# A change to a kernel

A Trainium2 kernel in raw Bass. Each change is traced through the code before it is run; then its result is given, and at the end why.

## The inputs

From the reference program:

~~~python
D_MODEL = 1024
BATCH = 1
SEQ = 256
DEPTH = 1
N_META = 16
S5_GROUP = 16
S5_GROUPS = 32
S5_WIDTH = S5_GROUP * S5_GROUPS
S5_STATE = 64
DT_MIN = 0.001
DT_MAX = 0.1
HG_HEADS = 4
HG_HEAD_DIM = 128
HG_WIDTH = HG_HEADS * HG_HEAD_DIM
CHUNK = 64
N_BRANCH = 2
IN_WIDTH = S5_WIDTH + 4 * HG_WIDTH + N_BRANCH * D_MODEL
IN_SPLITS = (S5_WIDTH, S5_WIDTH + HG_WIDTH, S5_WIDTH + 2 * HG_WIDTH,
             S5_WIDTH + 3 * HG_WIDTH, S5_WIDTH + 4 * HG_WIDTH)
N_EXPERTS = 32
TOP_K = 4
D_EXPERT = D_MODEL
SWIGLU_ALPHA = 1.702
SWIGLU_LIMIT = 7.0
MOE_BLOCK = 256
EPS = 1e-6
kernel_name = "hybrid_s5_hgrn2_moe_meta"
~~~

The reference program's inputs, by name, type and shape:

~~~text
x: float32 [1, 256, 1024]
meta_tokens: float32 [16, 1024]
norm1_gain: float32 [1, 1024]
w_in: float32 [1, 1024, 4608]
s5_lambda_re: float32 [1, 32, 64]
s5_lambda_im: float32 [1, 32, 64]
s5_log_dt: float32 [1, 32]
s5_b_re: float32 [1, 32, 64, 16]
s5_b_im: float32 [1, 32, 64, 16]
s5_c_re: float32 [1, 32, 16, 64]
s5_c_im: float32 [1, 32, 16, 64]
s5_d: float32 [1, 32, 16]
s5_w_glu: float32 [1, 512, 512]
hgrn_lb_logits: float32 [2, 512]
hgrn_norm_gain: float32 [1, 512]
w_branch_s5: float32 [1, 512, 1024]
w_branch_hgrn: float32 [1, 512, 1024]
w_out: float32 [1, 1024, 1024]
norm2_gain: float32 [1, 1024]
w_router: float32 [1, 1024, 32]
b_router: float32 [1, 32]
w_gate_up: float32 [1, 32, 1024, 2048]
b_gate_up: float32 [1, 32, 2048]
w_down: float32 [1, 32, 1024, 1024]
b_down: float32 [1, 32, 1024]
final_norm_gain: float32 [1024]
~~~

## The kernel

This version passes the check below. Parts that the changes do not touch are left out, as marked.

~~~python
from contextlib import ExitStack
import numpy as np
import concourse.bass as bass
from concourse import mybir
F32 = mybir.dt.float32
I32 = mybir.dt.int32
U32 = mybir.dt.uint32
ALU = mybir.AluOpType
ACT = mybir.ActivationFunctionType
AX = mybir.AxisListType.X
P = 128
META, SEQ = 16, 256
TOK = META + SEQ
D = 1024
KD = D // P
W5 = 512
KW = W5 // P
HEADS = 4
STATES = 32 * 64
ST = STATES // P
TT = SEQ // P
E = 32
TOPK = 4
SLOTS = 64
EXTRA = 16
ITEMS = E + EXTRA
PIECES = 12
PC = 2048
EPS = 1e-6
# ... lines 30 to 34 left out
C_ID, C_TRI, C_MASK = 0, P, 2 * P
C_T = C_MASK + len(LEVELS) * 64
C_IE = C_T + TOK
# ... lines 38 to 60 left out
def build(nc, a, out):
    with ExitStack() as ctx:
# ... lines 63 to 69 left out
        xnT = sb("xnT", [P, KD, TOK])
        uT = sb("uT", [P, KW, TOK])
        v_a = sb("v_a", [P, TT, W5])
        v_m = sb("v_m", [META, W5])
        ogT = sb("ogT", [P, KW, SEQ])
        gates = sb("gates", [P, 2 * KD, SEQ])
        w_mix = sb("w_mix", [P, 10240])
        ones = sb("ones", [P, P])
        prow = sb("prow", [32, P])
        pcol = sb("pcol", [P, 32])
# ... lines 80 to 85 stand in the diff
        idx = sb("idx", [1, ITEMS + 2], I32)
        def at(t, lo, *dims):
# ... lines 88 to 95 left out
        ident = cst[:, C_ID:C_ID + P]
        tri = cst[:, C_TRI:C_TRI + P]
        steps = cst[:, C_T:C_T + TOK]
        iota_e = cst[:, C_IE:C_IE + E]
# ... lines 100 to 104 left out
        xmn = ringf[0:META, 4 * PC:4 * PC + D]
        xm = ringf[0:META, 4 * PC + 1024:4 * PC + 1024 + D]
        s5r = at(ringf[0:ST], 4 * PC + 2112, 8, P)
# ... lines 108 to 128 left out
        xs = at(ringf, H0 + 4096, D)
        xs2 = at(ringf, H0 + 5120, D)
        junk = at(ringf, H0 + 6144, 976)
        M0 = B0
        y5 = at(ringf, M0, KW, SEQ)
# ... lines 134 to 143 left out
        qe = at(ringf, M0 + 3072, 1024)
# ... lines 145 to 150 left out
        o2 = at(ringf, M0 + 7232, 1024)
        yh = at(ringf, M0 + 8256, KW, SEQ)
        orn = at(ringf, M0 + 6208, 1024)
        w_out = at(ringf, 0, KD, D)
        mrg = xnT
        w_glu = at(w_mix, 0, KW, W5)
        w_b5 = at(w_mix, 2048, KW, D)
        w_bh = at(w_mix, 6144, KW, D)
        x2 = at(w_mix, 0, TT, D)
        x2T = at(w_mix, 2048, KD, SEQ)
# ... lines 161 to 165 left out
        ysl = at(w_mix, 6656, 512)
        ctr = at(w_mix, 7168, SEQ)
        pick = at(w_mix, 7424, TT, SLOTS)
        pickw = at(w_mix, 7552, TT, 2, SLOTS)
        ohb = at(w_mix, 7808, SLOTS)
        wrt = at(w_mix, 9472, KD, E)
# ... lines 172 to 178 stand in the diff
        mx = [rout[:, 320 + 8 * t:328 + 8 * t] for t in range(TT)]
        nmx = [rout[:, 336 + t:337 + t] for t in range(TT)]
        den = [rout[:, 338 + t:339 + t] for t in range(TT)]
        ixf = [rout[:, 340 + 4 * t:344 + 4 * t] for t in range(TT)]
        cnt, cx, first = (rout[0:E, 348 + j:349 + j] for j in range(3))
        neg = rout[0:E, 352:352 + P]
        oh = rout[0:E, 480:480 + ITEMS]
        ohc = rout[0:E, 528:528 + ITEMS]
        j3 = rout[0:E, 576:624]
        slT = rout[0:E, 640:640 + SEQ]
        wtT = rout[0:E, 896:896 + SEQ]
# ... lines 190 to 196 stand in the diff
                    bz_ready b_turned b_laid c_turned c_laid
                    proj proj_free bu bu_free ph rounded sines scanned xs5 y_add ysum ydone
                    gelu_in gelu_sig g5_ready glu_mm glu_sig f_sig q_sig og_sig f_ready logf
                    kq_ready decay_in decay_out level_in level_mm level_used diag_mm
                    eb_in eb_out kh_in kh_exp kh_ready kh_turned khT_ready st_mm st0_ready st1_ready stot_ready
# ... lines 202 to 208 stand in the diff
            s[n] = sem(n)
        landed = [sem(f"landed{i}") for i in range(PIECES)]
        x_d = a["x"].rearrange("b (t p) d -> p (b t) d", p=P)
# ... lines 212 to 214 left out
        GROUPS = [0, 2, 1, 3, 4, 5, 6, 7, 8]
        NG = len(GROUPS)
        def expert_piece(q, e, i):
            if i < KD:
                src = gu_d[:, bass.ds(e * KD + i, 1), :]
                dst = ring[:, i:i + 1, :]
            else:
                src = dn_d[:, bass.ds(e * KD + 2 * (i - KD), 2), :]
                dst = ring[:, i, :].rearrange("p (a n) -> p a n", a=2)
            q.dma_start(dst, src).then_inc(landed[i], 16)
# ... lines 225 to 231 stand in the diff
                    used += 3 if GROUPS[n - 2] == 3 else 4
                    sp.wait_ge(s["proj"], used)
                g = GROUPS[n]
                sp.dma_start(win[n % 2], win_d[:, :, g * 512:(g + 1) * 512]).then_inc(s["win%d" % (n % 2)], 16)
                if n == 2:
                    sp.dma_start(w_glu, a["s5_w_glu"].rearrange("l (k p) n -> p (l k) n", p=P)).then_inc(s["glu_w"], 16)
                if n == 4:
                    sp.dma_start(w_b5, a["w_branch_s5"].rearrange("l (k p) n -> p (l k) n", p=P)).then_inc(s["branch5_w"], 16)
                if n == 5:
                    sp.dma_start(w_bh, a["w_branch_hgrn"].rearrange("l (k p) n -> p (l k) n", p=P)).then_inc(s["branchh_w"], 16)
# ... lines 242 to 255 stand in the diff
            sp.wait_ge(s["idx_ready"], 1)
            n_items = sp.value_load(idx[0:1, ITEMS:ITEMS + 1], min_val=E, max_val=ITEMS - 1)
            with sp.Fori(1, n_items) as w:
                e = sp.value_load(idx[0:1, bass.ds(w, 1)], min_val=0, max_val=E - 1)
# ... lines 260 to 267 stand in the diff
        def _(pool):
            nc.gpsimd.memset(ones[:, :], 1.0).then_inc(s["ones_set"], 1)
# ... lines 270 to 276 stand in the diff
            n_ach = [0]
            def link(ins):
                n_ach[0] += 1
                ins.then_inc(s["ach"], 1)
                act.wait_ge(s["ach"], n_ach[0])
# ... lines 282 to 294 stand in the diff
            act.dma_start(bre, a["s5_b_re"].rearrange("l (i g) p h -> (g p) (l i) h", g=2)).then_inc(s["bload"], 16)
# ... lines 296 to 301 stand in the diff
            f(s5r[:, 4, :], s5r[:, 2, :], ACT.Exp).then_inc(s["s5r_exp"], 1)
# ... lines 303 to 313 stand in the diff
                f(turns, steps, ACT.Identity, scale=s5c[:, 1, i:i + 1]).then_inc(s["ph"], 1)
            def sines_of(i):
# ... lines 316 to 318 left out
                f(sinT[i % 2], frac[i % 2], ACT.Sin, scale=-TWO_PI)
# ... lines 320 to 322 left out
                f(cosT[i % 2], absf, ACT.Sin, scale=-TWO_PI, bias=zero_c[:, 1:2]).then_inc(s["sines"], 1)
            n_proj = [0]
            def proj_copy(dst, rows=P):
                n = n_proj[0]
# ... lines 327 to 339 stand in the diff
            def next_proj():
                d = dsts.pop(0)
                proj_copy(*d) if isinstance(d, tuple) else proj_copy(d)
            for i in range(ST):
                if i + 1 < ST:
# ... lines 345 to 349 left out
            f(yt, yt, ACT.Sigmoid, scale=GELU_C).then_inc(s["gelu_sig"], 1)
            act.wait_ge(s["acol"], 1)
            f(small[:, 20:24], small[:, 16:20], ACT.Sigmoid, scale=-1.0).then_inc(s["acol"], 1)
# ... lines 353 to 362 left out
            f(yt, ogT[:, :, :], ACT.Sigmoid).then_inc(s["og_sig"], 1)
# ... lines 364 to 373 left out
                f(dec, dec, ACT.Exp).then_inc(s["decay_out"], 1)
                next_proj()
# ... lines 376 to 384 stand in the diff
            for t in range(TT):
                f(ex[t], lg[t], ACT.Exp, bias=nmx[t]).then_inc(s["exped"], 1)
            act.wait_ge(s["idx_ready"], 1)
            n_items = act.value_load(idx[0:1, ITEMS:ITEMS + 1], min_val=E, max_val=ITEMS - 1)
            def combine_parts(w):
                act.wait_ge(s["ct_mm"], w + 1)
                f(ctr, ps[5][:, 0:SEQ], ACT.Copy).then_inc(s["ct_ready"], 1)
            with act.Fori(0, n_items) as w:
                combine_parts(w)
                act.wait_ge(s["gate_in"], w + 1)
                f(sgm, gt, ACT.Sigmoid, scale=1.702).then_inc(s["gate_sg"], 1)
                act.wait_ge(s["piece_used"], (w + 1) * PIECES)
                f(ysl, ps[4][:, :], ACT.Copy).then_inc(s["ysl_ready"], 1)
# ... lines 398 to 401 left out
        def _(pe):
            def mm(o, l, r, start, stop):
                return nc.tensor.matmul(o, l, r, start=start, stop=stop, skip_group_check=True)
            def tr(o, i, n=P):
                return nc.tensor.transpose(o, i, ident[0:n, 0:n])
            pe.wait_ge(s["consts"], 16)
            pe.wait_ge(s["ones_set"], 1)
            pe.wait_ge(s["rows"], 80)
            tr(ps[6][:, 0:32], prow[:, :], 32).then_inc(s["rows_turned"], 1)
            for t in range(TT):
                pe.wait_ge(s["xs_ready"], t + 1)
                for k in range(KD):
                    last = tr(ps[2 * t + k // 4][:, (k % 4) * P:(k % 4 + 1) * P], (xs, xs2)[t][:, k * P:(k + 1) * P])
                last.then_inc(s["turned_x"], 1)
            pe.wait_ge(s["xs_ready"], 3)
# ... lines 417 to 426 stand in the diff
                if m == 0:
                    pe.wait_ge(s["win%d" % (n % 2)], 16 * (n // 2 + 1))
                q = n_proj[0]
                n_proj[0] += 1
                if q >= 2:
                    pe.wait_ge(s["proj_free"], q - 1)
                for k in range(KD):
                    if g == 3:
                        lo, hi = ((META, META + P), (META + P, TOK), (0, META))[m]
                        last = mm(ps[q % 2][0:hi - lo, :], xnT[:, k, lo:hi], win[n % 2][:, k, :], k == 0, k == KD - 1)
                    else:
                        lo = 0 if g in (0, 2) else META
                        last = mm(ps[q % 2][:, 0:TOK - lo], win[n % 2][:, k, m * P:(m + 1) * P], xnT[:, k, lo:TOK],
                                  k == 0, k == KD - 1)
                last.then_inc(s["proj"], 1)
            def bu(i):
# ... lines 443 to 445 left out
                for c in range(2):
                    last = mm(ps[2 + 2 * (i % 2) + c][:, 0:TOK], blk[r:r + 32, c, i // 4, :], uT[r:r + 32, i // 4, :], True, True)
                last.then_inc(s["bu"], 1)
            def y_of(i):
                pe.wait_ge(s["xs5"], i + 1)
                r, t = 32 * (i % 4), i // 4
                o = ps[6 + t // 2][r:r + 32, (t % 2) * SEQ:(t % 2 + 1) * SEQ]
# ... lines 453 to 460 stand in the diff
                    last = tr(ps[2 + c][:, t * P:(t + 1) * P], bz[:, c, t, :])
            last.then_inc(s["b_turned"], 1)
            for c in range(2):
                for t in range(4):
                    last = tr(ps[4 + c][:, t * P:(t + 1) * P], cz[:, c, t, :])
# ... lines 466 to 468 left out
            pe.wait_ge(s["proj_free"], 4)
# ... lines 470 to 479 left out
            pe.wait_ge(s["glu_w"], 16)
# ... lines 481 to 499 left out
            for n, m in enumerate(LEVELS):
                pe.wait_ge(s["level_in"], n + 1)
                if n >= 2:
                    pe.wait_ge(s["level_used"], n - 1)
# ... lines 504 to 521 left out
            for h in range(HEADS):
                for c in range(TT):
                    j = 2 * h + c
                    o = ps[4 + j // 4][:, (j % 4) * P:(j % 4 + 1) * P]
# ... lines 526 to 580 stand in the diff
            last.then_inc(s["tr_mm"], 1)
            pe.wait_ge(s["cnt_ready"], 1)
            mm(ps[2][0:E, 1:2], tri[0:E, 0:E], cx, True, True)
            mm(ps[2][0:1, 2:3], ones[0:E, 0:1], cx, True, True).then_inc(s["start_mm"], 1)
            pe.wait_ge(s["oh_ready"], 1)
            for t in range(TT):
                o = ps[4 + t]
                mm(o[:, 0:ITEMS], slT[:, t * P:(t + 1) * P], oh, True, False)
                mm(o[:, 0:ITEMS], neg, ohc, False, True)
# ... lines 590 to 601 stand in the diff
                    pe.wait_ge(s["xg_ready"], w)
                for k in range(KD):
                    for t in range(TT):
                        last = mm(ps[2][:, k * SLOTS:(k + 1) * SLOTS], x2[:, t, k * P:(k + 1) * P], pick[:, t, :],
                                  k == 0 and t == 0, t == TT - 1)
                last.then_inc(s["gathered"], 1)
            def turn_last(w1):
                pe.wait_ge(s["w_pickw"], w1)
                pe.wait_ge(s["added1"], w1)
# ... lines 611 to 613 left out
            def add_last(w):
                pe.wait_ge(s["ct_ready"], w + 1)
                pe.wait_ge(s["ysl_ready"], w + 1)
# ... lines 617 to 626 left out
            with pe.Fori(0, n_items) as w:
                turn_last(pe.snap(w + 1))
                pe.wait_ge(s["xg_ready"], w + 1)
                pe.wait_ge(s["h_done"], w + 1)
                pe.wait_ge(s["ohb_ready"], w + 1)
# ... lines 632 to 642 left out
                pe.wait_ge(s["h_done"], w + 2)
                for c in range(4):
                    last = tr(ps[3][:, c * P:(c + 1) * P], up[:, c * P:(c + 1) * P])
                last.then_inc(s["h_turned"], 1)
# ... lines 647 to 659 stand in the diff
            add_last(n_items)
        @block.vector
        def _(dve):
            n_dch = [0]
            V = nc.vector
            def link(ins):
                n_dch[0] += 1
                ins.then_inc(s["dch"], 1)
                dve.wait_ge(s["dch"], n_dch[0])
            def tt(o, i0, i1, op):
                return V.tensor_tensor(out=o, in0=i0, in1=i1, op=op)
            def ts(o, i, s1, s2, op0, op1=None):
                return V.tensor_scalar(o, i, s1, s2, op0, op1) if op1 is not None else V.tensor_scalar(o, i, s1, None, op0)
            def stt(o, i0, sc, i1, op0, op1):
                return V.scalar_tensor_tensor(out=o, in0=i0, scalar=sc, in1=i1, op0=op0, op1=op1)
            def wide(col, n):
# ... lines 676 to 682 stand in the diff
            dve.wait_ge(s["s5r_exp"], 1)
            tt(R2(2), R2(0), dt2, MU).then_inc(s["s5r_v"], 1)
            link(tt(R2(3), R2(1), dt2, MU))
            link(ts(R(6), R(3), float(1 / (2 * np.pi)), MAGIC, MU, AD))
            link(ts(R(6), R(6), MAGIC, None, SU))
# ... lines 688 to 693 left out
            ts(R(5), R(5), -0.5, None, ALU.max).then_inc(s["s5r_ang"], 1)
# ... lines 695 to 710 left out
            tt(q2, R(6), R(0), MU)
# ... lines 712 to 743 stand in the diff
            dve.wait_ge(s["bload"], 32)
            dve.wait_ge(s["consts"], 16)
            cr, ci = wide(s5c[:, 2, :], 16), wide(s5c[:, 3, :], 16)
# ... lines 747 to 756 left out
            dve.wait_ge(s["cload"], 32)
# ... lines 758 to 761 left out
            def fraction(i):
# ... lines 763 to 766 left out
                stt(frac[i % 2], rnd, MAGIC, turns, SU, SU).then_inc(s["rounded"], 1)
# ... lines 768 to 804 left out
            dve.wait_ge(s["ysum"], ST)
# ... lines 806 to 811 left out
            tt(yt, yt, y5, MU).then_inc(s["gelu_in"], 1)
            tt(small[:, 16:20], pcol[:, 20:24], pcol[:, 16:20], SU).then_inc(s["acol"], 1)
            dve.wait_ge(s["gelu_sig"], 1)
            tt(g5, y5, yt, MU).then_inc(s["g5_ready"], 1)
# ... lines 816 to 826 left out
            tt(y5, g5, sg, MU).then_inc(s["y5_ready"], 1)
            V.tensor_copy(kc.rearrange("p (a n) -> p a n", a=KW), kT[:, :, META:TOK]).then_inc(s["kq_ready"], 1)
# ... lines 829 to 842 left out
            V.tensor_copy(bc.rearrange("p (a n) -> p a n", a=KW), bT[:, :, META:TOK]).then_inc(s["eb_in"], 1)
# ... lines 844 to 855 left out
            tt(kh, kh, kT[:, :, 0:META + P], MU).then_inc(s["kh_ready"], 1)
            dve.wait_ge(s["eb_out"], 1)
            tt(qe, eb, qT.rearrange("p a b -> p (a b)"), MU).then_inc(s["qe_ready"], 1)
# ... lines 859 to 865 left out
            def level_sum(n):
# ... lines 867 to 869 left out
                ins = tt(tmpl, ps[2 + n % 2][:, :].rearrange("p (a n) -> p a n", a=8), mk, MU)
                ins.then_inc(s["level_used"], 1)
                dve.wait_ge(s["level_used"], n + 1)
                so = stf.rearrange("p (c m) -> p c m", m=2 * m)[:, :, m:2 * m]
                ins = tt(so, so, tmpl.rearrange("p a b -> p (a b)").rearrange("p (c m) -> p c m", m=m), AD)
                if n == len(LEVELS) - 1:
                    ins.then_inc(s["stot_ready"], 1)
# ... lines 877 to 895 left out
            link(V.tensor_copy(st0, ps[6][:, :].rearrange("p (a n) -> p a n", a=4)))
# ... lines 897 to 930 stand in the diff
                dve.wait_ge(s["root_out"], 4 + t)
                link(V.reciprocal(small[:, 34 + t:35 + t], small[:, 32 + t:33 + t]))
                ts(x2[:, t, :], x[:, t, :], small[:, 34 + t:35 + t], None, MU).then_inc(s["x2_ready"], 1)
# ... lines 934 to 965 stand in the diff
                ins = stt(cx, cnt, float(SLOTS * j), cx, ALU.is_gt, AD)
                if j == 2:
                    link(ins)
            ins.then_inc(s["cnt_ready"], 1)
            V.memset(neg, -float(SLOTS))
# ... lines 971 to 982 left out
            V.tensor_copy(slT, ps[3][0:E, 0:SEQ])
            V.tensor_copy(wtT, ps[3][0:E, SEQ:2 * SEQ]).then_inc(s["oh_ready"], 1)
            dve.wait_ge(s["item_mm"], 1)
            V.tensor_copy(idx[0:1, 0:ITEMS], ps[6][0:1, 0:ITEMS]).then_inc(s["added0"], 1)
            ts(idx[0:1, ITEMS + 1:ITEMS + 2], ps[2][0:1, 2:3], float(E + 1), None, AD)
# ... lines 988 to 1004 stand in the diff
                return last
            def take_gathered(w):
                dve.wait_ge(s["gathered"], w + 1)
                tt(xgT, ps[2][:, :].rearrange("p (a n) -> p a n", a=KD), wide(gain2, SLOTS), MU).then_inc(s["xg_ready"], 1)
            def add_item(w, t):
# ... lines 1010 to 1012 left out
                last.then_inc(s[("added0", "added1")[t]], 1)
# ... lines 1014 to 1019 stand in the diff
            take_gathered(0)
            with dve.Fori(0, n_items) as w:
                picks(w + 1).then_inc(s["pick_ready"], 1)
                dve.wait_ge(s["piece_used"], w * PIECES + KD)
                ts(gt, ps[0][:, :], LIMIT, None, ALU.min).then_inc(s["gate_in"], 1)
                ts(up, ps[1][:, :], LIMIT, -LIMIT, ALU.min, ALU.max).then_inc(s["w_gate"], 1)
                dve.wait_ge(s["w_gate"], w + 1)
                stt(up, up, 1.0, gt, AD, MU).then_inc(s["w_up"], 1)
# ... lines 1028 to 1034 stand in the diff
                add_item(w, 1)
                dve.wait_ge(s["ct_mm"], w + 1)
                for t in range(TT):
                    for h in range(2):
                        last = ts(pickw[:, t, h, :], iota_s, islot[:, t, bass.ds(w, 1)], iwt[:, t, bass.ds(w, 1)],
# ... lines 1040 to 1045 stand in the diff
            dve.wait_ge(s["lastgain"], 16)
            for t in range(TT):
                link(V.tensor_tensor_reduce(x2[:, t, :], x[:, t, :], x[:, t, :], 1.0, 0.0, MU, AD, small[:, 40 + t:41 + t]))
                ts(small[:, 40 + t:41 + t], small[:, 40 + t:41 + t], 1.0 / D, EPS, MU, AD).then_inc(s["var_in"], 1)
                dve.wait_ge(s["root_out"], 6 + t)
                link(V.reciprocal(small[:, 42 + t:43 + t], small[:, 40 + t:41 + t]))
                stt(x2[:, t, :], x[:, t, :], small[:, 42 + t:43 + t], fgain, MU, MU).then_inc(s["w_last"], 1)
# ... lines 1053 to 1070 left out
~~~

## The check

Each version is built for the chip and then run in the instruction-level simulator with its race detector on. The run must end, and the outputs must be finite and agree with the reference within bounds. A version can fail by a data race, a semaphore race, a deadlock, NaN or inf, wrong values, a read of memory that it has not written, or a refusal by the build. The simulator fills memory that was never written with NaN and refuses most reads of bytes that still belong to an earlier tile. The race detector takes semaphore waits and drains, with what follows from them, as order. Queue order serves between TensorE's matmuls and transposes, except in the row-tile case below; on another engine it does not order a compute instruction's write after an earlier compute instruction's read, whatever the distance. It also counts as data races, when nothing orders them, two engines on one PSUM bank and 32-partition quadrant, reads included; two matmuls from different row tiles of one tiling mode into one bank and quadrant; and two Pool instructions in which different Q7 cores both read or both write the same 16 partitions, the cores being counted from each operand's start partition. A wait on an engine's compute instruction covers its earlier compute instructions. Most reads of SBUF or PSUM bytes last written under another tensor's name are refused, padding included.

## Change 1, to the kernel above

~~~diff
--- before.py
+++ after.py
@@ -80,6 +80,7 @@
         s5c = sb("s5c", [P, 4, ST])
         blk = sb("blk", [P, 4, 4, P])
         small = sb("small", [P, 64])
+        rms = small[:, 48:64]
         zero_c = sb("zero_c", [P, 4])
         rout = sb("rout", [P, 1400])
         ix = sb("ix", [P, TT, 8], U32)
@@ -172,7 +173,7 @@
         brt = w_mix[0:1, 9728:9728 + E]
         gatesf = gates[:, :, :].rearrange("p a b -> p (a b)")
         bgu = gatesf[:, 0:2 * D]
-        bdn = gatesf[0:E, 2 * D:3 * D]
+        bdn = gatesf[:, 2 * D:3 * D]
         fgain = gatesf[:, 3 * D:4 * D]
         ps = [ctx.enter_context(nc.psum_tensor(f"ps{i}", [P, 512], F32)) for i in range(8)]
         lg, ex, mask, slot, wt = ([rout[:, 64 * j + 32 * t:64 * j + 32 * t + E] for t in range(TT)] for j in range(5))
@@ -190,7 +191,7 @@
         islot = at(rout, 1152, TT, ITEMS)
         iwt = at(rout, 1248, TT, ITEMS)
         s = {}
-        for n in """consts xload meta rows s5rows bload cload glu_w branch5_w branchh_w out_w expert_rows
+        for n in """consts xload0 xload1 meta rows s5rows bload cload glu_w branch5_w branchh_w out_w expert_rows
                     router_w router_b lastgain win0 win1 out_stored
                     ones_set xs_ready xs_free turned_x xnT_ready turned_m xmT_ready
                     rows_turned cols_ready s5rows_turned s5cols_ready s5r_exp s5r_ang s5r_sin s5r_v
@@ -202,7 +203,7 @@
                     qe_ready o_mm o2_ready ms_mm yh_ready y5_ready gate_sig br_mm br_free mrg_ready wo_mm
                     h_ready x2_ready x2_turned x2T_ready logit_mm logits_in exped mask_ready
                     rank_mm slot_ready tr_mm cnt_ready start_mm oh_ready item_mm items_ready idx_ready
-                    acc0_mm
+                    rms_out ohb_used diag_ready inv_mm
                     pick_ready gathered xg_ready gate_in gate_sg h_done yT_ready
                     ct_mm ct_ready ysl_ready comb0 comb1 added0 added1 piece_used w_last
                     acol dch ach w_gate w_up pad_zero ohb_ready h_turned hT_ready  w_pickw var_in root_out""".split():
@@ -225,7 +226,15 @@
         block = ctx.enter_context(nc.Block())
         @block.sync
         def _(sp):
-            sp.dma_start(x[:, :, :], x_d).then_inc(s["xload"], 16)
+            for t in range(TT):
+                sp.dma_start(x[:, t, :], x_d[:, t, :]).then_inc(s["xload%d" % t], 16)
+            sp.dma_start(xm[:, :], a["meta_tokens"]).then_inc(s["meta"], 16)
+            pr = lambda n, k: a[n].rearrange("l (k p) -> (l k) p", p=P)
+            sp.dma_start(prow[0:8, :], pr("norm1_gain", 8)).then_inc(s["rows"], 16)
+            sp.dma_start(prow[8:16, :], pr("norm2_gain", 8)).then_inc(s["rows"], 16)
+            sp.dma_start(prow[16:24, :], pr("hgrn_lb_logits", 8)).then_inc(s["rows"], 16)
+            sp.dma_start(prow[24:28, :], pr("hgrn_norm_gain", 4)).then_inc(s["rows"], 16)
+            sp.dma_start(prow[28:32, :], a["s5_d"].rearrange("l (k g) h -> (l k) (g h)", k=4)).then_inc(s["rows"], 16)
             used = 0
             for n in range(NG):
                 if n >= 2:
@@ -242,14 +251,14 @@
             sp.wait_ge(s["proj"], 4 * NG - 1)
             sp.dma_start(w_out, a["w_out"].rearrange("l (k p) n -> p (l k) n", p=P)).then_inc(s["out_w"], 16)
             sp.wait_ge(s["br_mm"], 16)
+            sp.dma_start(wrt, a["w_router"].rearrange("l (k p) n -> p (l k) n", p=P)).then_inc(s["router_w"], 16)
+            sp.dma_start(brt, a["b_router"]).then_inc(s["router_b"], 16)
             for i in range(4, PIECES):
                 expert_piece(sp, 0, i)
             sp.wait_ge(s["mrg_ready"], 4)
             sp.dma_start(bgu[0:E, :], a["b_gate_up"].rearrange("l e n -> (l e) n")).then_inc(s["expert_rows"], 16)
-            sp.dma_start(bdn, a["b_down"].rearrange("l e n -> (l e) n")).then_inc(s["expert_rows"], 16)
+            sp.dma_start(bdn[0:E, :], a["b_down"].rearrange("l e n -> (l e) n")).then_inc(s["expert_rows"], 16)
             sp.dma_start(fgain, a["final_norm_gain"].rearrange("(o n) -> o n", o=1).to_broadcast([P, D])).then_inc(s["lastgain"], 16)
-            sp.dma_start(wrt, a["w_router"].rearrange("l (k p) n -> p (l k) n", p=P)).then_inc(s["router_w"], 16)
-            sp.dma_start(brt, a["b_router"]).then_inc(s["router_b"], 16)
             sp.wait_ge(s["wo_mm"], 4)
             for i in range(4):
                 expert_piece(sp, 0, i)
@@ -260,8 +269,8 @@
                 for i in range(PIECES):
                     sp.wait_ge(s["piece_used"], (w - 1) * PIECES + i + 1)
                     expert_piece(sp, e, i)
-            sp.wait_ge(s["w_last"], TT)
-            for t in range(TT):
+            for t in range(TT):
+                sp.wait_ge(s["w_last"], t + 1)
                 sp.dma_start(out.rearrange("b (t p) d -> p (b t) d", p=P)[:, t, :], x2[:, t, :]).then_inc(s["out_stored"], 16)
             sp.wait_ge(s["out_stored"], 16 * TT)
         @block.gpsimd
@@ -270,7 +279,8 @@
             pool.wait_ge(s["mrg_ready"], 4)
             for q in range(1, 4):
                 nc.gpsimd.memset(ohb[32 * q:32 * q + 32, :], 0.0)
-                last = nc.gpsimd.memset(bgu[32 * q:32 * q + 32, :], 0.0)
+                nc.gpsimd.memset(bgu[32 * q:32 * q + 32, :], 0.0)
+                last = nc.gpsimd.memset(bdn[32 * q:32 * q + 32, :], 0.0)
             last.then_inc(s["pad_zero"], 1)
         @block.scalar
         def _(act):
@@ -282,13 +292,6 @@
             def f(o, i, fn, **k):
                 return nc.scalar.activation(o, i, fn, **k)
             act.dma_start(cst[:, :], a["shape_consts"]).then_inc(s["consts"], 16)
-            act.dma_start(xm[:, :], a["meta_tokens"]).then_inc(s["meta"], 16)
-            pr = lambda n, k: a[n].rearrange("l (k p) -> (l k) p", p=P)
-            act.dma_start(prow[0:8, :], pr("norm1_gain", 8)).then_inc(s["rows"], 16)
-            act.dma_start(prow[8:16, :], pr("norm2_gain", 8)).then_inc(s["rows"], 16)
-            act.dma_start(prow[16:24, :], pr("hgrn_lb_logits", 8)).then_inc(s["rows"], 16)
-            act.dma_start(prow[24:28, :], pr("hgrn_norm_gain", 4)).then_inc(s["rows"], 16)
-            act.dma_start(prow[28:32, :], a["s5_d"].rearrange("l (k g) h -> (l k) (g h)", k=4)).then_inc(s["rows"], 16)
             act.dma_start(s5r[:, 0, :], a["s5_lambda_re"].rearrange("l (i g) p -> (l i) (g p)", g=2)).then_inc(s["s5rows"], 16)
             act.dma_start(s5r[:, 1, :], a["s5_lambda_im"].rearrange("l (i g) p -> (l i) (g p)", g=2)).then_inc(s["s5rows"], 16)
             act.dma_start(small[0:ST, 0:2], a["s5_log_dt"].rearrange("l (i g) -> (l i) g", g=2)).then_inc(s["s5rows"], 16)
@@ -296,6 +299,12 @@
             act.dma_start(bim, a["s5_b_im"].rearrange("l (i g) p h -> (g p) (l i) h", g=2)).then_inc(s["bload"], 16)
             act.dma_start(cn[:, 0], a["s5_c_re"].rearrange("l (t g) h p -> (g h) (l t) p", t=4)).then_inc(s["cload"], 16)
             act.dma_start(cn[:, 1], a["s5_c_im"].rearrange("l (t g) h p -> (g h) (l t) p", t=4)).then_inc(s["cload"], 16)
+            def root(n, v):
+                act.wait_ge(s["var_in"], n)
+                f(v, v, ACT.Sqrt).then_inc(s["root_out"], 1)
+            for t in range(TT):
+                root(1 + t, small[:, 4 + t:5 + t])
+            root(3, small[0:META, 8:9])
             act.wait_ge(s["s5rows"], 48)
             f(small[0:ST, 2:4], small[0:ST, 0:2], ACT.Exp).then_inc(s["s5r_exp"], 1)
             act.wait_ge(s["s5r_v"], 1)
@@ -303,11 +312,6 @@
             act.wait_ge(s["s5r_ang"], 1)
             f(s5r[:, 6, :], s5r[:, 5, :], ACT.Sin, scale=TWO_PI).then_inc(s["s5r_sin"], 1)
             f(s5r[:, 7, :], s5r[:, 5, :], ACT.Sin, scale=TWO_PI / 2).then_inc(s["s5r_sin"], 1)
-            def root(n, v):
-                act.wait_ge(s["var_in"], n)
-                f(v, v, ACT.Sqrt).then_inc(s["root_out"], 1)
-            root(1, small[:, 4:6])
-            root(2, small[0:META, 8:9])
             def turns_of(i):
                 if i >= 1:
                     act.wait_ge(s["rounded"], i)
@@ -327,13 +331,14 @@
                 n_proj[0] += 1
                 act.wait_ge(s["proj"], n + 1)
                 f(dst, ps[n % 2][0:rows, 0:dst.free_size()], ACT.Copy).then_inc(s["proj_free"], 1)
+            for m in range(3):
+                proj_copy(uT[:, m, :])
             act.wait_ge(s["s5cols_ready"], 1)
             act.wait_ge(s["consts"], 16)
             turns_of(0)
             turns_of(1)
-            for m in range(4):
-                proj_copy(uT[:, m, :])
             sines_of(0)
+            proj_copy(uT[:, 3, :])
             dsts = [kT[:, m, :] for m in range(4)] + [qT[:, m, :] for m in range(4)]
             dsts += [v_a[:, 0, :], v_a[:, 1, :], (v_m[:, :], META)] + [ogT[:, m, :] for m in range(4)]
             dsts += [gates[:, m, :] for m in range(16)]
@@ -376,9 +381,17 @@
             while dsts:
                 next_proj()
             act.wait_ge(s["proj_free"], 4 * NG - 1)
-            for b in range(4):
+            def gate_sigmoids(b):
                 f(gates[:, 4 * b:4 * b + 4, :], gates[:, 4 * b:4 * b + 4, :], ACT.Sigmoid).then_inc(s["gate_sig"], 1)
-            root(3, qe)
+            gate_sigmoids(0)
+            gate_sigmoids(1)
+            act.wait_ge(s["o_mm"], 1)
+            for b in range(2):
+                f(o2[:, 512 * b:512 * b + 512], ps[4 + b][:, :], ACT.Square).then_inc(s["o2_ready"], 1)
+            act.wait_ge(s["ms_mm"], 1)
+            f(rms[:, 0:8], ps[7][:, 0:8], ACT.Sqrt, scale=1.0 / P, bias=zero_c[:, 2:3]).then_inc(s["rms_out"], 1)
+            gate_sigmoids(2)
+            gate_sigmoids(3)
             root(4, small[:, 32:33])
             root(5, small[:, 33:34])
             act.wait_ge(s["logits_in"], TT)
@@ -417,10 +430,6 @@
             for k in range(KD):
                 last = tr(ps[5][:, k * META:(k + 1) * META], xmn[:, k * P:(k + 1) * P], META)
             last.then_inc(s["turned_m"], 1)
-            pe.wait_ge(s["s5r_v"], 2)
-            for j, row in enumerate((4, 5, 2, 3)):
-                last = tr(ps[7][:, j * ST:(j + 1) * ST], s5r[:, row, :], ST)
-            last.then_inc(s["s5rows_turned"], 1)
             n_proj = [0]
             def proj_tile(n, m):
                 g = GROUPS[n]
@@ -453,8 +462,13 @@
                 mm(o, blk[:, 2, t, r:r + 32], xre[i % 2][:, META:TOK], True, False)
                 mm(o, blk[:, 3, t, r:r + 32], xim[i % 2][:, META:TOK], False, True).then_inc(s["ysum"], 1)
             pe.wait_ge(s["xnT_ready"], 1)
-            for m in range(4):
+            for m in range(3):
                 proj_tile(0, m)
+            pe.wait_ge(s["s5r_v"], 2)
+            for j, row in enumerate((4, 5, 2, 3)):
+                last = tr(ps[7][:, j * ST:(j + 1) * ST], s5r[:, row, :], ST)
+            last.then_inc(s["s5rows_turned"], 1)
+            proj_tile(0, 3)
             pe.wait_ge(s["bz_ready"], 1)
             for c in range(2):
                 for t in range(4):
@@ -526,55 +540,64 @@
                     mm(o, (st0, st1)[c][:, h, :], qe[:, j * P:(j + 1) * P], j % 4 == 0, False)
                     last = mm(o, v_a[:, c, h * P:(h + 1) * P], stot[:, j, :], False, j % 4 == 3)
             last.then_inc(s["o_mm"], 1)
-            pe.wait_ge(s["o2_ready"], 1)
+            def branch(br, b):
+                w, y = ((w_b5, y5), (w_bh, yh))[br]
+                for j in range(2):
+                    m = 2 * b + j
+                    for k in range(KW):
+                        last = mm(ps[4 * br + b][:, j * SEQ:(j + 1) * SEQ], w[:, k, m * P:(m + 1) * P], y[:, k, :],
+                                  k == 0 and j == 0, k == KW - 1)
+                    last.then_inc(s["br_mm"], 1)
+            pe.wait_ge(s["branch5_w"], 16)
+            pe.wait_ge(s["y5_ready"], 1)
+            pe.wait_ge(s["proj_free"], 4 * NG - 1)
+            pe.wait_ge(s["level_used"], 7)
+            branch(0, 0)
+            pe.wait_ge(s["o2_ready"], 2)
+            for j in range(8):
+                last = mm(ps[7][:, j:j + 1], o2[:, j * P:(j + 1) * P], ones[:, 0:1], j == 0, j == 7)
+            last.then_inc(s["ms_mm"], 1)
+            branch(0, 1)
+            pe.wait_ge(s["diag_ready"], 1)
             for b in range(2):
-                last = mm(ps[6 + b][:, :], ones[:, :], o2[:, 512 * b:512 * b + 512], True, True)
-            last.then_inc(s["ms_mm"], 1)
-            pe.wait_ge(s["branch5_w"], 16)
+                last = mm(ps[6 + b][:, :], ones[:, :], qe[:, 512 * b:512 * b + 512], True, True)
+            last.then_inc(s["inv_mm"], 1)
+            branch(0, 2)
+            branch(0, 3)
             pe.wait_ge(s["branchh_w"], 16)
-            pe.wait_ge(s["y5_ready"], 1)
-            pe.wait_ge(s["proj_free"], 35)
-            pe.wait_ge(s["level_used"], 7)
+            pe.wait_ge(s["yh_ready"], 2)
             for b in range(4):
-                for br, (w, y) in enumerate(((w_b5, y5), (w_bh, yh))):
-                    if b >= 2:
-                        pe.wait_ge(s["br_free"], 2 * (b - 2) + br + 1)
-                    if b == 0 and br == 1:
-                        pe.wait_ge(s["yh_ready"], 1)
-                    for j in range(2):
-                        m = 2 * b + j
-                        for k in range(KW):
-                            last = mm(ps[2 * (b % 2) + br][:, j * SEQ:(j + 1) * SEQ], w[:, k, m * P:(m + 1) * P], y[:, k, :],
-                                      k == 0 and j == 0, k == KW - 1)
-                        last.then_inc(s["br_mm"], 1)
+                branch(1, b)
             pe.wait_ge(s["out_w"], 16)
-            pe.wait_ge(s["mrg_ready"], 4)
             for t in range(TT):
                 for b in range(2):
                     for k in range(KD):
-                        last = mm(ps[4 + 2 * t + b][:, :], mrg[:, k, t * P:(t + 1) * P], w_out[:, k, 512 * b:512 * b + 512],
+                        if t == 0 and b == 0 and k % 2 == 0:
+                            pe.wait_ge(s["mrg_ready"], k // 2 + 1)
+                        last = mm(ps[2 * t + b][:, :], mrg[:, k, t * P:(t + 1) * P], w_out[:, k, 512 * b:512 * b + 512],
                                   k == 0, k == KD - 1)
                     last.then_inc(s["wo_mm"], 1)
             for t in range(TT):
                 pe.wait_ge(s["x2_ready"], t + 1)
                 for k in range(KD):
-                    last = tr(ps[2 * t + k // 4][:, (k % 4) * P:(k % 4 + 1) * P], x2[:, t, k * P:(k + 1) * P])
+                    last = tr(ps[4 + 2 * t + k // 4][:, (k % 4) * P:(k % 4 + 1) * P], x2[:, t, k * P:(k + 1) * P])
                 last.then_inc(s["x2_turned"], 1)
             pe.wait_ge(s["router_w"], 16)
             pe.wait_ge(s["router_b"], 16)
-            for t in range(TT):
-                pe.wait_ge(s["x2T_ready"], t + 1)
-                for k in range(KD):
-                    mm(ps[4 + t][:, 0:E], x2T[:, k, t * P:(t + 1) * P], wrt[:, k, :], k == 0, False)
-                mm(ps[4 + t][:, 0:E], ones[0:1, :], brt, False, True).then_inc(s["logit_mm"], 1)
-            pe.wait_ge(s["mask_ready"], TT)
+            pe.wait_ge(s["x2T_ready"], TT)
+            for k in range(KD):
+                for t in range(TT):
+                    mm(ps[t][:, 0:E], x2T[:, k, t * P:(t + 1) * P], wrt[:, k, :], k == 0, False)
+            for t in range(TT):
+                mm(ps[t][:, 0:E], ones[0:1, :], brt, False, True).then_inc(s["logit_mm"], 1)
+            pe.wait_ge(s["mask_ready"], 1)
             mm(ps[0][:, 0:E], tri, mask[0], True, True)
             mm(ps[1][:, 0:E], tri, mask[1], True, False)
             mm(ps[1][:, 0:E], ones[:, :], mask[0], False, True)
             for t in range(TT):
                 last = mm(ps[2][0:E, 0:1], mask[t], ones[:, 0:1], t == 0, t == TT - 1)
             last.then_inc(s["rank_mm"], 1)
-            pe.wait_ge(s["slot_ready"], TT)
+            pe.wait_ge(s["slot_ready"], 1)
             for t in range(TT):
                 tr(ps[3][0:E, t * P:(t + 1) * P], slot[t])
                 last = tr(ps[3][0:E, (2 + t) * P:(3 + t) * P], wt[t])
@@ -590,12 +613,6 @@
                 mm(o[:, 64:64 + ITEMS], wtT[:, t * P:(t + 1) * P], oh, True, True)
             mm(ps[6][0:1, 0:ITEMS], cst[0:E, C_PI:C_PI + 1], oh, True, True).then_inc(s["item_mm"], 1)
             pe.wait_ge(s["expert_rows"], 32)
-            pe.wait_ge(s["items_ready"], 1)
-            for t in range(TT):
-                for b in range(2):
-                    o = (ps[4], ps[5], ps[0], ps[1])[2 * t + b]
-                    last = mm(o[:, :], wtT[:, t * P:(t + 1) * P], bdn[:, 512 * b:512 * b + 512], True, True)
-            last.then_inc(s["acc0_mm"], 1)
             def gather(w):
                 pe.wait_ge(s["pick_ready"], w + 1)
                 if not isinstance(w, int):
@@ -647,13 +664,16 @@
                 gather(w + 1)
                 pe.wait_ge(s["hT_ready"], w + 1)
                 pe.wait_ge(s["added1"], w + 2)
+                for h in range(2):
+                    last = mm(ps[4][SLOTS * h:SLOTS * (h + 1), :], ohb, bdn[:, 512 * h:512 * h + 512], True, False)
+                last.then_inc(s["ohb_used"], 1)
                 for k in range(KD):
                     if k % 2 == 0:
                         pe.wait_ge(landed[KD + k // 2], 16 * (w + 1))
                     wv = ring[:, KD + k // 2, (k % 2) * D:(k % 2 + 1) * D]
                     for h in range(2):
                         last = mm(ps[4][SLOTS * h:SLOTS * (h + 1), :], hT[:, k % 4, k // 4, :], wv[:, 512 * h:512 * h + 512],
-                                  k == 0, k == KD - 1)
+                                  False, k == KD - 1)
                     if k % 2 == 1:
                         last.then_inc(s["piece_used"], 1)
             turn_last(n_plus)
@@ -676,7 +696,33 @@
                 return col.unsqueeze(2).to_broadcast([col.shape[0], col.shape[1], n])
             MU, AD, SU = ALU.mult, ALU.add, ALU.subtract
             V.memset(zero_c[:, 0:1], 0.0)
+            V.memset(zero_c[:, 2:3], EPS)
             link(V.memset(zero_c[:, 1:2], float(np.float32(np.pi / 2))))
+            for t in range(TT):
+                dve.wait_ge(s["xload%d" % t], 16)
+                link(V.tensor_tensor_reduce((xs, xs2)[t], x[:, t, :], x[:, t, :], 1.0, 0.0, MU, AD, small[:, 4 + t:5 + t]))
+                ts(small[:, 4 + t:5 + t], small[:, 4 + t:5 + t], 1.0 / D, EPS, MU, AD).then_inc(s["var_in"], 1)
+            for t in range(TT):
+                dve.wait_ge(s["root_out"], t + 1)
+                link(V.reciprocal(small[:, 6 + t:7 + t], small[:, 4 + t:5 + t]))
+                ts((xs, xs2)[t], x[:, t, :], small[:, 6 + t:7 + t], None, MU).then_inc(s["xs_ready"], 1)
+            dve.wait_ge(s["meta"], 16)
+            link(V.tensor_tensor_reduce(xmn, xm[:, :], xm[:, :], 1.0, 0.0, MU, AD, small[0:META, 8:9]))
+            ts(small[0:META, 8:9], small[0:META, 8:9], 1.0 / D, EPS, MU, AD).then_inc(s["var_in"], 1)
+            dve.wait_ge(s["root_out"], 3)
+            link(V.reciprocal(small[0:META, 9:10], small[0:META, 8:9]))
+            ts(xmn, xm[:, :], small[0:META, 9:10], None, MU).then_inc(s["xs_ready"], 1)
+            dve.wait_ge(s["rows_turned"], 1)
+            link(V.tensor_copy(pcol[:, :], ps[6][:, 0:32]))
+            gain1, gain2 = pcol[:, 0:8], pcol[:, 8:16]
+            for t in range(TT):
+                dve.wait_ge(s["turned_x"], t + 1)
+                for b in range(2):
+                    tt(xnT[:, 4 * b:4 * b + 4, META + t * P:META + (t + 1) * P],
+                       ps[2 * t + b][:, :].rearrange("p (a n) -> p a n", a=4), wide(gain1[:, 4 * b:4 * b + 4], P), MU)
+            dve.wait_ge(s["turned_m"], 1)
+            tt(xnT[:, :, 0:META], ps[5][:, 0:KD * META].rearrange("p (a n) -> p a n", a=KD), wide(gain1, META), MU)\
+                .then_inc(s["xnT_ready"], 1)
             R = lambda j: s5r[:, j, :]
             R2 = lambda j: s5r[:, j, :].rearrange("p (g n) -> p g n", g=2)
             dt2 = wide(small[0:ST, 2:4], 64)
@@ -712,32 +758,6 @@
             link(tt(q3, R(7), R(1), MU))
             link(tt(q2, q2, q3, SU))
             tt(R(3), q2, q1, MU).then_inc(s["s5r_v"], 1)
-            dve.wait_ge(s["xload"], 16)
-            for t in range(TT):
-                last = V.tensor_tensor_reduce((xs, xs2)[t], x[:, t, :], x[:, t, :], 1.0, 0.0, MU, AD, small[:, 4 + t:5 + t])
-            link(last)
-            ts(small[:, 4:6], small[:, 4:6], 1.0 / D, EPS, MU, AD).then_inc(s["var_in"], 1)
-            dve.wait_ge(s["meta"], 16)
-            link(V.tensor_tensor_reduce(xmn, xm[:, :], xm[:, :], 1.0, 0.0, MU, AD, small[0:META, 8:9]))
-            ts(small[0:META, 8:9], small[0:META, 8:9], 1.0 / D, EPS, MU, AD).then_inc(s["var_in"], 1)
-            dve.wait_ge(s["root_out"], 1)
-            link(V.reciprocal(small[:, 6:8], small[:, 4:6]))
-            for t in range(TT):
-                ts((xs, xs2)[t], x[:, t, :], small[:, 6 + t:7 + t], None, MU).then_inc(s["xs_ready"], 1)
-            dve.wait_ge(s["root_out"], 2)
-            link(V.reciprocal(small[0:META, 9:10], small[0:META, 8:9]))
-            ts(xmn, xm[:, :], small[0:META, 9:10], None, MU).then_inc(s["xs_ready"], 1)
-            dve.wait_ge(s["rows_turned"], 1)
-            link(V.tensor_copy(pcol[:, :], ps[6][:, 0:32]))
-            gain1, gain2 = pcol[:, 0:8], pcol[:, 8:16]
-            for t in range(TT):
-                dve.wait_ge(s["turned_x"], t + 1)
-                for b in range(2):
-                    tt(xnT[:, 4 * b:4 * b + 4, META + t * P:META + (t + 1) * P],
-                       ps[2 * t + b][:, :].rearrange("p (a n) -> p a n", a=4), wide(gain1[:, 4 * b:4 * b + 4], P), MU)
-            dve.wait_ge(s["turned_m"], 1)
-            tt(xnT[:, :, 0:META], ps[5][:, 0:KD * META].rearrange("p (a n) -> p a n", a=KD), wide(gain1, META), MU)\
-                .then_inc(s["xnT_ready"], 1)
             dve.wait_ge(s["s5rows_turned"], 1)
             V.tensor_copy(s5c[:, :, :], ps[7][:, 0:4 * ST].rearrange("p (a n) -> p a n", a=4)).then_inc(s["s5cols_ready"], 1)
             dve.wait_ge(s["s5cols_ready"], 1)
@@ -897,34 +917,35 @@
             for h in range(HEADS):
                 last = stt(st1[:, h, :], st0[:, h, :], eb[:, h * SEQ + P - 1:h * SEQ + P], ps[7][:, h * P:(h + 1) * P], MU, AD)
             last.then_inc(s["st1_ready"], 1)
-            dve.wait_ge(s["o_mm"], 1)
             for b in range(2):
-                last = V.tensor_copy(orn[:, 512 * b:512 * b + 512], ps[4 + b][:, :])
-            link(last)
-            tt(o2, orn, orn, MU).then_inc(s["o2_ready"], 1)
-            dve.wait_ge(s["ms_mm"], 1)
+                dve.wait_ge(s["o2_ready"], b + 1)
+                tt(orn[:, 512 * b:512 * b + 512], ps[4 + b][:, :], ogT[:, 2 * b:2 * b + 2, :].rearrange("p a b -> p (a b)"), MU)
+            def merge(br, b):
+                dve.wait_ge(s["gate_sig"], 2 * br + 2)
+                dve.wait_ge(s["br_mm"], 8 * br + 2 * b + 2)
+                return tt((mrg[:, 2 * b:2 * b + 2, 0:SEQ], gates[:, KD + 2 * b:KD + 2 * b + 2, :])[br],
+                          ps[4 * br + b][:, :].rearrange("p (a n) -> p a n", a=2),
+                          gates[:, br * KD + 2 * b:br * KD + 2 * b + 2, :], MU)
+            link(merge(0, 0))
+            dve.wait_ge(s["rms_out"], 1)
+            link(V.reciprocal(rms[:, 8:16], rms[:, 0:8]))
+            tt(qe.rearrange("p (a n) -> p a n", a=8), wide(rms[:, 8:16], P), ident.unsqueeze(1).to_broadcast([P, 8, P]), MU)\
+                .then_inc(s["diag_ready"], 1)
+            merge(0, 1)
+            dve.wait_ge(s["inv_mm"], 1)
             for b in range(2):
-                last = ts(qe[:, 512 * b:512 * b + 512], ps[6 + b][:, :], 1.0 / P, EPS, MU, AD)
-            last.then_inc(s["var_in"], 1)
-            dve.wait_ge(s["root_out"], 3)
-            link(V.reciprocal(qe, qe))
-            link(tt(orn, orn, qe, MU))
-            tt(yh, orn.rearrange("p (a n) -> p a n", a=KW), ogT[:, :, :], MU).then_inc(s["yh_ready"], 1)
-            dve.wait_ge(s["gate_sig"], 4)
+                tt(yh[:, 2 * b:2 * b + 2, :], orn[:, 512 * b:512 * b + 512].rearrange("p (a n) -> p a n", a=2),
+                   ps[6 + b][:, :].rearrange("p (a n) -> p a n", a=2), MU).then_inc(s["yh_ready"], 1)
+            for b in range(2, 4):
+                merge(0, b)
             for b in range(4):
-                for br in range(2):
-                    dve.wait_ge(s["br_mm"], 4 * b + 2 * br + 2)
-                    ins = tt((mrg[:, 2 * b:2 * b + 2, 0:SEQ], gates[:, KD + 2 * b:KD + 2 * b + 2, :])[br],
-                             ps[2 * (b % 2) + br][:, :].rearrange("p (a n) -> p a n", a=2),
-                             gates[:, br * KD + 2 * b:br * KD + 2 * b + 2, :], MU)
-                    ins.then_inc(s["br_free"], 1)
-                dve.wait_ge(s["br_free"], 2 * b + 2)
+                link(merge(1, b))
                 tt(mrg[:, 2 * b:2 * b + 2, 0:SEQ], mrg[:, 2 * b:2 * b + 2, 0:SEQ], gates[:, KD + 2 * b:KD + 2 * b + 2, :], AD)\
                     .then_inc(s["mrg_ready"], 1)
             for t in range(TT):
                 for b in range(2):
                     dve.wait_ge(s["wo_mm"], 2 * t + b + 1)
-                    last = tt(x[:, t, 512 * b:512 * b + 512], ps[4 + 2 * t + b][:, :], x[:, t, 512 * b:512 * b + 512], AD)
+                    last = tt(x[:, t, 512 * b:512 * b + 512], ps[2 * t + b][:, :], x[:, t, 512 * b:512 * b + 512], AD)
                 link(last)
                 link(V.tensor_tensor_reduce(x2[:, t, :], x[:, t, :], x[:, t, :], 1.0, 0.0, MU, AD, small[:, 32 + t:33 + t]))
                 ts(small[:, 32 + t:33 + t], small[:, 32 + t:33 + t], 1.0 / D, EPS, MU, AD).then_inc(s["var_in"], 1)
@@ -934,32 +955,35 @@
             for t in range(TT):
                 dve.wait_ge(s["x2_turned"], t + 1)
                 for b in range(2):
-                    last = tt(x2T[:, 4 * b:4 * b + 4, t * P:(t + 1) * P], ps[2 * t + b][:, :].rearrange("p (a n) -> p a n", a=4),
+                    last = tt(x2T[:, 4 * b:4 * b + 4, t * P:(t + 1) * P], ps[4 + 2 * t + b][:, :].rearrange("p (a n) -> p a n", a=4),
                               wide(gain2[:, 4 * b:4 * b + 4], P), MU)
                 last.then_inc(s["x2T_ready"], 1)
-            for t in range(TT):
-                dve.wait_ge(s["logit_mm"], t + 1)
-                link(V.tensor_copy(lg[t], ps[4 + t][:, 0:E]))
-                link(V.max(mx[t], lg[t]))
+            both = range(TT)
+            dve.wait_ge(s["logit_mm"], TT)
+            link([V.tensor_copy(lg[t], ps[t][:, 0:E]) for t in both][-1])
+            link([V.max(mx[t], lg[t]) for t in both][-1])
+            for t in both:
                 ts(nmx[t], mx[t][:, 0:1], -1.0, None, MU).then_inc(s["logits_in"], 1)
-                link(V.max_index(ix[:, t, :], mx[t], lg[t]))
-                link(V.tensor_copy(ixf[t], ix[:, t, 0:TOPK]))
-                link(ts(mask[t], iota_e, ixf[t][:, 0:1], None, ALU.is_equal))
-                for k in range(1, TOPK):
-                    ins = stt(mask[t], iota_e, ixf[t][:, k:k + 1], mask[t], ALU.is_equal, AD)
-                    if k < TOPK - 1:
-                        link(ins)
-                ins.then_inc(s["mask_ready"], 1)
-            dve.wait_ge(s["mask_ready"], TT)
+            link([V.max_index(ix[:, t, :], mx[t], lg[t]) for t in both][-1])
+            link([V.tensor_copy(ixf[t], ix[:, t, 0:TOPK]) for t in both][-1])
+            link([ts(mask[t], iota_e, ixf[t][:, 0:1], None, ALU.is_equal) for t in both][-1])
+            for k in range(1, TOPK):
+                last = [stt(mask[t], iota_e, ixf[t][:, k:k + 1], mask[t], ALU.is_equal, AD) for t in both][-1]
+                if k < TOPK - 1:
+                    link(last)
+            last.then_inc(s["mask_ready"], 1)
+            dve.wait_ge(s["mask_ready"], 1)
             dve.wait_ge(s["exped"], TT)
+            link([tt(ex[t], ex[t], mask[t], MU) for t in both][-1])
+            link([V.tensor_reduce(den[t], ex[t], AX, AD) for t in both][-1])
+            link([V.reciprocal(den[t], den[t]) for t in both][-1])
+            for t in both:
+                ts(wt[t], ex[t], den[t], None, MU)
             dve.wait_ge(s["rank_mm"], 1)
-            for t in range(TT):
-                link(tt(ex[t], ex[t], mask[t], MU))
-                link(V.tensor_reduce(den[t], ex[t], AX, AD))
-                link(V.reciprocal(den[t], den[t]))
-                ts(wt[t], ex[t], den[t], None, MU)
-                link(stt(slot[t], mask[t], 4096.0, ps[t][:, 0:E], MU, AD))
-                ts(slot[t], slot[t], -4096.0, None, AD).then_inc(s["slot_ready"], 1)
+            link([stt(slot[t], mask[t], 4096.0, ps[t][:, 0:E], MU, AD) for t in both][-1])
+            for t in both:
+                last = ts(slot[t], slot[t], -4096.0, None, AD)
+            last.then_inc(s["slot_ready"], 1)
             link(V.tensor_copy(cnt, ps[2][0:E, 0:1]))
             link(ts(cx, cnt, float(SLOTS), None, ALU.is_gt))
             for j in (2, 3):
@@ -988,17 +1012,8 @@
             ts(idx[0:1, ITEMS:ITEMS + 1], ps[2][0:1, 2:3], float(E), None, AD).then_inc(s["idx_ready"], 1)
             for t in range(TT):
                 V.tensor_copy(islot[:, t, :], ps[4 + t][:, 0:ITEMS])
-                last = V.tensor_copy(iwt[:, t, :], ps[4 + t][:, 64:64 + ITEMS])
-            last.then_inc(s["items_ready"], 1)
-            dve.wait_ge(s["items_ready"], 1)
-            V.memset(ysl, 0.0).then_inc(s["ysl_ready"], 1)
-            V.memset(pickw, 0.0).then_inc(s["w_pickw"], 1)
-            dve.wait_ge(s["acc0_mm"], 1)
-            for t in range(TT):
-                for b in range(2):
-                    o = (ps[4], ps[5], ps[0], ps[1])[2 * t + b]
-                    last = tt(x[:, t, 512 * b:512 * b + 512], o[:, :], x[:, t, 512 * b:512 * b + 512], AD)
-                last.then_inc(s[("added1", "h_done")[t]], 1)
+                V.tensor_copy(iwt[:, t, :], ps[4 + t][:, 64:64 + ITEMS]).then_inc(s[("h_done", "added1")[t]], 1)
+            dve.wait_ge(s["added1"], 1)
             def picks(w):
                 for t in range(TT):
                     last = ts(pick[:, t, :], iota_s, islot[:, t, bass.ds(w, 1)], None, ALU.is_equal)
@@ -1014,6 +1029,8 @@
             def expert_of(w):
                 return V.tensor_copy(ohb[0:E, :], oh[:, bass.ds(w, 1)].to_broadcast([E, SLOTS]))
             picks(0).then_inc(s["pick_ready"], 1)
+            V.memset(ysl, 0.0).then_inc(s["ysl_ready"], 1)
+            V.memset(pickw, 0.0).then_inc(s["w_pickw"], 1)
             dve.wait_ge(s["pad_zero"], 1)
             expert_of(0).then_inc(s["ohb_ready"], 1)
             n_items = dve.value_load(idx[0:1, ITEMS:ITEMS + 1], min_val=E, max_val=ITEMS - 1)
@@ -1028,7 +1045,6 @@
                 dve.wait_ge(s["w_up"], w + 1)
                 dve.wait_ge(s["gate_sg"], w + 1)
                 tt(up, up, sgm, MU).then_inc(s["h_done"], 1)
-                expert_of(w + 1).then_inc(s["ohb_ready"], 1)
                 add_item(w, 0)
                 dve.wait_ge(s["h_turned"], w + 1)
                 V.tensor_copy(hT, ps[3][:, :].rearrange("p (a b c) -> p a b c", a=4, b=2)).then_inc(s["hT_ready"], 1)
@@ -1040,6 +1056,8 @@
                                   ALU.is_equal, MU)
                 last.then_inc(s["w_pickw"], 1)
                 take_gathered(w + 1)
+                dve.wait_ge(s["ohb_used"], w + 1)
+                expert_of(w + 1).then_inc(s["ohb_ready"], 1)
             add_item(n_items, 0)
             add_item(n_items, 1)
             dve.wait_ge(s["added1"], n_items + 2)
~~~

### Trace

1. Hunks in order.
 - `rms` names columns 48:64 of `small`; `bdn` grows from 32 to 128 partitions.
 - `xload` splits into `xload0/1`; `acc0_mm` becomes `rms_out ohb_used diag_ready inv_mm`.
 - SP takes over the meta and `prow` loads; router loads move up to after `br_mm` 16; output stores wait per `t`.
 - Pool also zeroes `bdn[32:128]`.
 - ACT: three roots move to the front, `uT` copies are reordered, and Square and Sqrt for the HGRN norm join the gate sigmoids.
 - PE: the `s5r` transposes move behind three projections. Branch banks become `ps[4*br+b]`, `wo` takes `ps[0..3]`, the x2 transposes `ps[4..7]`, the logits `ps[0..1]`. `acc0` goes, and a bias matmul opens the down group.
 - DVE: input norm goes first, merges and the head norm are rewritten, routing is batched, seeding of `h_done`/`added1` changes, and `expert_of` moves.

2. Startup counts. DVE raises `var_in` to 1 and 2 for `t` = 0 and 1, then 3 for meta. ACT's roots wait 1, 2, 3, and DVE waits `root_out` 1, 2, 3. Later `root(4)` and `root(5)` meet the two increments after `wo`, and the last norm waits `root_out` 6+t. With `root(3, qe)` gone and one root added in front, the totals are unchanged. `rows` still gets 5×16 = 80, all of which PE awaits. Each half of `x` has its own semaphore, so a wait for 16 means that the whole half has landed.

3. Does the new front order form a cycle? ACT's roots need only DVE's first block. DVE then needs `rows_turned`, `turned_x` and `turned_m`, and PE reaches those with `consts`, `ones_set`, `rows` and `xs_ready`. After `xnT_ready`, PE's tiles q = 0 and 1 run freely; q = 2 needs `proj_free` 1. ACT gives that after its S5 exponentials and sines, whose partner on DVE follows `xnT_ready`. PE then waits `s5r_v` 2, transposes, and runs q = 3 (`proj_free` 2; ACT makes three copies before it waits `s5cols_ready`). The chain advances.

4. ACT now runs `sines_of(0)` before the fourth `uT` copy, while PE waits `proj_free` 4. Does the sine need anything behind that wait? It needs DVE's first fraction. `turns_of(1)` waits `rounded` 1 and already stood before all four copies, so that fraction did not depend on `proj_free` 4. The middle lines of `sines_of` are left out; nothing printed closes a cycle.

5. PSUM at startup: DVE's reads of `ps[0..3]`, `ps[5]` and `ps[6]` precede `xnT_ready`, which PE awaits before its projections. S5 scratch may lie over `xs`, but DVE has waited `turned_x` 2 and `turned_m` 1 before S5 arithmetic.

6. HGRN norm. ACT waits `o_mm` and squares `ps[4]`, then `ps[5]`. DVE reads `ps[4]` only after `o2_ready` 1 and `ps[5]` after 2, so two readers never share a bank. PE waits `o2_ready` 2 and forms eight columns: `o2[:, jP:(j+1)P]` is [128 channels, 128 tokens], giving [128 tokens, 1]. Only j = 0 has start. That clears the bank's bits in the written quadrants, so columns 1 to 7 find clear bits and overwrite; the Trainium skill's page "PSUM — Partial Sum Buffer" gives this as the idiom for disjoint columns.

7. Sqrt takes `scale=1/P` and bias `zero_c[:, 2:3]`. DVE writes that column before the linked memset, and ACT's earlier `var_in` waits order it. `rms` columns 48..63 miss 0..9, 16..27 and 32..43. The reciprocal is linked. `qe` becomes diag(1/rms) for each j; PE's reads of the old `qe` ended before `rms_out`. `ones.T @ qe` gives 1/rms of token n on every partition, layout j·128+n, matching `orn`. PE overwrites `ps[7]` after `diag_ready`, hence after ACT's read.

8. Is `orn` ready for the `yh` products? `link(merge(0, 0))` follows the `orn` writes on DVE and its wait covers them. Each product has one PSUM operand and one in SBUF, within the limit for VectorE.

9. Branches. `branch(0,b)` writes `ps[0..3]`, guarded by `proj_free` 35 and `level_used` 7. `br_mm` reaches 2, 4, 6, 8, then 10..16; `merge` waits 8br+2b+2, the same numbers. `gate_sig` 2 covers rows 0..7, 4 covers 8..15. `branch(1,b)` writes `ps[4..7]` after `yh_ready` 2, which follows DVE's reads of all four; ACT's squares were awaited. PE waits for `diag_ready` after `branch(0,1)`, while DVE needs `o2_ready` 2, `gate_sig` 2, `br_mm` 2 and `rms_out` for it, so no cycle.

10. Merging: `link(merge(1,b))` completes before the sum reads `mrg` and the gates, and it covers the earlier `merge(0,*)`. `mrg` is `xnT`; PE's projection reads precede `br_mm`. `wo` waits `mrg_ready` k//2+1 at k = 0, 2, 4, 6; the first covers DVE's reads of `ps[0..3]`. `t` = 1 needs nothing more.

11. Early router loads: `wrt` at 9472..9727 and `brt` at 9728.. lie inside `w_bh` (6144..10239). `br_mm` 16 means that PE's reads of it are over. Expert pieces 4 to 11 over `yh`, `orn` and `qe` were behind the same wait, and PE had awaited `yh_ready` 2.

12. Routing. x2 transposes go to `ps[4..7]`, read last by merges before `x2_ready`. Logits go to `ps[0]` and `ps[1]`, one group per bank, interleaved harmlessly. Every batched dependent stage is linked on its last instruction, which covers the first. The slot pass waits `rank_mm`; `slot_ready` covers `wt`.

13. Seeds: `h_done` gets 1 at t = 0, `added1` gets 1 at t = 1. PE's first `turn_last` needs `added1` 1, which covers DVE's reads of `ps[4]` and `ps[5]`. `h_done` 1 precedes the t = 1 copies, but guards `ps[0]`/`ps[1]`, whose last DVE read was the slot pass. The `picks(0)` reads of `islot` follow the wait on `added1`.

14. Is dropping `acc0` correct? Each item's rows gain `ohb.T @ bdn` = its expert's `b_down`, then are scaled by `pickw`; the sum equals the removed `wtT` product. Rows 32..127 of `ohb` and `bdn` are zeroed by Pool; `pad_zero` then `ohb_ready` orders that, and `expert_rows` 32 the DMAs. Both halves start True, at partitions 0..63 and 64..127: different quadrants, so neither clears the other. All later matmuls accumulate.

15. Item loop, w = 0: PE waits `added1` 2, writes the bias and raises `ohb_used` 1; DVE, past `take_gathered(1)`, waits 1, writes expert 1 and raises `ohb_ready` 2 for PE's w = 1. At w = 5 the numbers are 6 and 7. `gathered` w+2 is issued before the bias, and `added1` w+2 before `take_gathered`, so neither side blocks. The last trip reads column n_items, at most 47 of 48.

16. Moved memsets: `ysl_ready` and `w_pickw` still reach PE before use, and ACT's first `ysl` write follows PE's use of it. Stores wait `w_last` t+1, raised after each half of `x2`.

17. Weighing: no fault stands. The riskiest new access is the second read of `ohb` in the down group against DVE's rewrite, closed by `dve.wait_ge(s["ohb_used"], w + 1)`. Left-out lines of the comb matmuls and of `sines_of` keep some doubt. The forecast is that the version passes.

Verdict before the run: it passes the check (chance of passing: 85 in 100).

### Result

The version passed the check.

## Why change 1 passed

A near version failed with a semaphore race:

~~~text
SemaphoreRace: DVE (I-1547) waits for semaphore $101 xload >= 16, which can be met by SP (I-52) (incremented it to 16) and also by SP (I-53) (incremented it to 32): on hardware the wait may pass after either.
~~~

From that version to this one:

~~~diff
--- before.py
+++ after.py
@@ -192,5 +192,5 @@
         iwt = at(rout, 1248, TT, ITEMS)
         s = {}
-        for n in """consts xload meta rows s5rows bload cload glu_w branch5_w branchh_w out_w expert_rows
+        for n in """consts xload0 xload1 meta rows s5rows bload cload glu_w branch5_w branchh_w out_w expert_rows
                     router_w router_b lastgain win0 win1 out_stored
                     ones_set xs_ready xs_free turned_x xnT_ready turned_m xmT_ready
@@ -228,5 +228,5 @@
         def _(sp):
             for t in range(TT):
-                sp.dma_start(x[:, t, :], x_d[:, t, :]).then_inc(s["xload"], 16)
+                sp.dma_start(x[:, t, :], x_d[:, t, :]).then_inc(s["xload%d" % t], 16)
             sp.dma_start(xm[:, :], a["meta_tokens"]).then_inc(s["meta"], 16)
             pr = lambda n, k: a[n].rearrange("l (k p) -> (l k) p", p=P)
@@ -700,5 +700,5 @@
             link(V.memset(zero_c[:, 1:2], float(np.float32(np.pi / 2))))
             for t in range(TT):
-                dve.wait_ge(s["xload"], 16 * (t + 1))
+                dve.wait_ge(s["xload%d" % t], 16)
                 link(V.tensor_tensor_reduce((xs, xs2)[t], x[:, t, :], x[:, t, :], 1.0, 0.0, MU, AD, small[:, 4 + t:5 + t]))
                 ts(small[:, 4 + t:5 + t], small[:, 4 + t:5 + t], 1.0 / D, EPS, MU, AD).then_inc(s["var_in"], 1)
@@ -918,6 +918,6 @@
                 last = stt(st1[:, h, :], st0[:, h, :], eb[:, h * SEQ + P - 1:h * SEQ + P], ps[7][:, h * P:(h + 1) * P], MU, AD)
             last.then_inc(s["st1_ready"], 1)
-            dve.wait_ge(s["o_mm"], 1)
             for b in range(2):
+                dve.wait_ge(s["o2_ready"], b + 1)
                 tt(orn[:, 512 * b:512 * b + 512], ps[4 + b][:, :], ogT[:, 2 * b:2 * b + 2, :].rearrange("p a b -> p (a b)"), MU)
             def merge(br, b):
~~~

The weakest place is the split load of `x`. SP issues two DMAs back to back, one per `t`, with no wait between them. DVE waits for the first half alone before its `tensor_tensor_reduce`.

In this version each half has its own semaphore: `.then_inc(s["xload%d" % t], 16)` and `dve.wait_ge(s["xload%d" % t], 16)`. Only one DMA can bring each semaphore to 16, so the wait names its half.

The near version counted both on `xload` and waited `16 * (t + 1)`. The message names that pair: the wait for 16 can be met by SP I-52 or by SP I-53. The rule is in the message, and the Trainium skill's page "DMA: Bandwidth & Descriptors" gives the chip's side: two DMAs in flight that share a semaphore can fill the count together before the first has landed.

The near version differs in one more line. It had one `dve.wait_ge(s["o_mm"], 1)` before the `orn` products, where this version waits `o2_ready` b+1. With only `o_mm`, DVE's reads of `ps[4]` and `ps[5]` could meet ACT's Square on the same bank. The message does not mention that, so a collision there is likely but not run as a separate case.

The trace in hindsight. The forecast was right. Step 2 decided it ("Each half of `x` has its own semaphore"), and step 6 closed the second differing line: ACT's square of each bank precedes DVE's read. Recounted: `rows` 5×16 = 80; `br_mm` 2 to 16 against 8br+2b+2; `rms` 48 to 63; `wrt` 9472 to 9727; `ohb_used` 1 and `ohb_ready` 2 at w = 0.

Step 4 rested on left-out lines of `sines_of`, and step 17 kept doubt about those and the comb matmuls; the pass settles both for the simulator. Step 5's "S5 scratch may lie over `xs`" was a guess, harmless by the waits it cites.

To carry over. When one load is split into several DMAs so that a consumer can start on the first part, check that each part has its own semaphore, or that each later part's increment is ordered after the wait for the earlier part or after the increments which that wait counted. When ScalarE and VectorE both come to read one PSUM bank, check that a wait orders the reads.
